# A change to a kernel

A Trainium2 kernel in Tile for eight cores. Each change is traced through the code before it is run; then its result is given, and at the end why.

## The inputs

From the reference program:

~~~python
D_MODEL = 1024
BATCH = 1
SEQ = 1024
DEPTH = 1
MEM_LEN = 256
CONV_CH = D_MODEL
CONV_K = 31
DIFF_HEADS = D_MODEL // 128
DIFF_HEAD_DIM = 64
DIFF_V_DIM = 2 * DIFF_HEAD_DIM
DIFF_WIDTH = DIFF_HEADS * DIFF_V_DIM
X_HEADS = 4
X_HEAD_DIM = D_MODEL // X_HEADS
X_WIDTH = X_HEADS * X_HEAD_DIM
N_BRANCH = 3
Q_BLOCK = 128
IN_SIZES = (
    2 * CONV_CH,
    CONV_CH,
    DIFF_WIDTH,
    DIFF_WIDTH,
    DIFF_WIDTH,
    DIFF_WIDTH,
    X_WIDTH,
    X_WIDTH,
    N_BRANCH * D_MODEL,
)
IN_COLS = sum(IN_SIZES)
IN_SPLITS = tuple(int(c) for c in np.cumsum(IN_SIZES)[:-1])
kernel_name = "hybrid_conformer_diffattn_memxattn_gated"
_drawn_inputs = setup_float32
def setup_float32(seed: int = 0) -> dict:
    key = jax.random.key(0)
    ks = jax.random.split(key, 24)
    f32 = jnp.float32
    L, D = DEPTH, D_MODEL
    def nrm(k, shape, scale):
        return jax.random.normal(k, shape, f32) * scale
    def gain(k, shape):
        return 1.0 + 0.05 * jax.random.normal(k, shape, f32)
    return {
        "x": jax.random.normal(ks[0], (BATCH, SEQ, D), f32),
        "mem": jax.random.normal(ks[1], (BATCH, MEM_LEN, D), f32),
        "norm_g": gain(ks[2], (L, D)),
        "mem_norm_g": gain(ks[3], (L, D)),
        "w_in": nrm(ks[4], (L, D, IN_COLS), D ** -0.5),
        "conv_dw": nrm(ks[5], (L, CONV_K, CONV_CH), CONV_K ** -0.5),
        "conv_dw_b": nrm(ks[6], (L, CONV_CH), 0.02),
        "conv_ln_g": gain(ks[7], (L, CONV_CH)),
        "conv_ln_b": nrm(ks[8], (L, CONV_CH), 0.02),
        "w_conv_proj": nrm(ks[9], (L, CONV_CH, D), CONV_CH ** -0.5),
        "diff_qn_g": gain(ks[10], (L, DIFF_HEAD_DIM)),
        "diff_kn_g": gain(ks[11], (L, DIFF_HEAD_DIM)),
        "lambda_q1": nrm(ks[12], (L, DIFF_HEAD_DIM), 0.1),
        "lambda_k1": nrm(ks[13], (L, DIFF_HEAD_DIM), 0.1),
        "lambda_q2": nrm(ks[14], (L, DIFF_HEAD_DIM), 0.1),
        "lambda_k2": nrm(ks[15], (L, DIFF_HEAD_DIM), 0.1),
        "diff_subln_g": gain(ks[16], (L, DIFF_V_DIM)),
        "w_diff_proj": nrm(ks[17], (L, DIFF_WIDTH, D), DIFF_WIDTH ** -0.5),
        "w_mem_kv": nrm(ks[18], (L, D, 2 * X_WIDTH), D ** -0.5),
        "x_qn_g": gain(ks[19], (L, X_HEAD_DIM)),
        "x_kn_g": gain(ks[20], (L, X_HEAD_DIM)),
        "w_x_proj": nrm(ks[21], (L, X_WIDTH, D), X_WIDTH ** -0.5),
        "w_out": nrm(ks[22], (L, D, D), D ** -0.5),
    }
def setup_float32(seed=0):
    import zlib
    import numpy as np
    out = dict(_drawn_inputs(seed))
    spreads = {}
    factors = {'mem_norm_g': 8.0,
     'conv_dw_b': 7.5,
     'conv_ln_g': 15.86,
     'conv_ln_b': 41.654,
     'diff_qn_g': 4.55,
     'diff_kn_g': 4.884,
     'lambda_q1': 3.276,
     'lambda_q2': 200.0,
     'diff_subln_g': 13.503,
     'x_qn_g': 8.0,
     'x_kn_g': 8.0}
    for name, (base, spread) in spreads.items():
        noise = np.random.default_rng([zlib.crc32(name.encode()), seed]).standard_normal(out[name].shape)
        drawn = base * np.exp(spread * noise) if base else spread * noise
        out[name] = __import__('jax').numpy.asarray(drawn.astype(out[name].dtype))
    for name, factor in factors.items():
        out[name] = (out[name] * factor).astype(out[name].dtype)
    return out
def setup_inputs():
    return {k: jnp.asarray(v).astype(jnp.bfloat16) for k, v in setup_float32(0).items()}
~~~

## The kernel

This version passes the check below.

~~~python
import numpy as np
import concourse.bass as bass
from concourse import mybir
BF = mybir.dt.bfloat16
F32 = mybir.dt.float32
H16 = mybir.dt.float16
AF = mybir.ActivationFunctionType
OP = mybir.AluOpType
AX = mybir.AxisListType
G8 = ("core_a", "core_b", "hbm")
GROUPS = [list(range(8))]
SET_N = "natural_log_exp_and_others"
SET_S = "silu_and_others"
def input_shard_spec():
    return {
        "conv_dw": (None, None, G8),
        "conv_dw_b": (None, G8),
    }
def kernel(tc, ins, outs):
    nc = tc.nc
    out = outs[0]
    ds = bass.ds
    slopes = nc.inline_tensor(
        np.repeat((2.0 ** -np.arange(1, 9)).astype(np.float32)[:, None], 128, 1), name="slopes"
    )
    with (
        tc.sbuf_pool(name="persist", bufs=1) as P,
        tc.sbuf_pool(name="work", bufs=2) as W,
        tc.psum_pool(name="psum", bufs=1) as PS,
        tc.manual_schedule(),
    ):
        def mm(dt=F32):
            return PS.tile([128, 512] if dt == F32 else [128, 1024], dt, name="mm", tag="mm", bufs=3)
        def big(dt=F32):
            return PS.tile([128, 1024] if dt == F32 else [128, 2048], dt, name="s", tag="s", bufs=2)
        pid = nc.sync.partition_id()
        hoff = (pid // 2) * 256
        c128 = pid * 128
        pe_half = nc.tensor.partition_id() % 2
        hT = P.tile([128, 2, 8, 8, 64], H16, name="hT", tag="hT")
        cin = P.tile([128, 8, 2, 128], BF, name="cin")
        xin = P.tile([128, 8, 2, 64], BF, name="xin")
        din = P.tile([128, 8, 128], BF, name="din")
        xo = P.tile([128, 1024], BF, name="xo")
        xrows = ins["x"][0].rearrange("(h t) f -> h t f", h=2)
        for h in range(2):
            nc.sync.dma_start(out=xo[64 * h:64 * h + 64], in_=xrows[h, ds(pid * 64, 64)])
        memn = P.tile([128, 2, 1024], BF, name="memn", tag="e4", bufs=2)
        nc.sync.dma_start(out=memn[:], in_=ins["mem"][0].rearrange("(b p) f -> p b f", p=128))
        win = ins["w_in"][0].rearrange("(k p) c -> p k c", p=128)
        wkv = ins["w_mem_kv"][0].rearrange("(k p) c -> p k c", p=128)
        def load_w(name, src, width=128):
            t = P.tile([128, 8, width], BF, name=name, tag=f"w{width}", bufs=7 if width == 128 else 3)
            nc.sync.dma_start(out=t[:], in_=src)
            return t
        wxk = load_w("wxk", wkv[:, :, ds(hoff, 256)], 256)
        wxv = load_w("wxv", wkv[:, :, ds(1024 + hoff, 256)], 256)
        wb = load_w("wb", win[:, :, ds(1024 + c128, 128)])
        slope = P.tile([128, 1], F32, name="slope")
        nc.sync.dma_start(out=slope[:], in_=slopes[ds(pid, 1), :].rearrange("a p -> p a"))
        ident = P.tile([128, 128], BF, name="ident")
        nc.gpsimd.memset(ident[:], 1.0)
        nc.gpsimd.affine_select(out=ident[:], in_=ident[:], compare_op=OP.is_equal, fill=0.0, base=0,
                                pattern=[[-1, 128]], channel_multiplier=1)
        idh = P.tile([128, 128], H16, name="idh")
        nc.gpsimd.tensor_copy(idh[:], ident[:])
        eps6 = P.tile([128, 1], F32, name="eps6")
        nc.gpsimd.memset(eps6[:], 1e-6)
        eps5 = P.tile([128, 1], F32, name="eps5")
        nc.gpsimd.memset(eps5[:], 1e-5)
        vec = P.tile([128, 72], F32, name="vec")
        cols = {}
        def col(key):
            return vec[:, cols[key][0]:cols[key][0] + cols[key][1]]
        def vrows(specs, base):
            n = sum(k for _, _, k, _ in specs)
            t = P.tile([n, 128], BF, name=f"vr{base}")
            r0 = 0
            for eng, key, k, srcs in specs:
                w = 128 // len(srcs)
                for j, src in enumerate(srcs):
                    eng.dma_start(out=t[r0:r0 + k, w * j:w * j + w], in_=src)
                cols[key] = (base + r0, k)
                r0 += k
            return t, n
        def vk(key):
            return [ins[key][0].rearrange("(k p) -> k p", p=128)]
        vrA, nA = vrows([(nc.scalar, "norm_g", 8, vk("norm_g")), (nc.scalar, "mem_norm_g", 8, vk("mem_norm_g")),
                         (nc.scalar, "x_kn_g", 2, vk("x_kn_g"))], 0)
        nc.scalar.preload_act_table_set(SET_N)
        vrB, nB = vrows([(nc.scalar, "conv_dw", 31, [ins["conv_dw"][0]]), (nc.scalar, "conv_dw_b", 1, vk("conv_dw_b")),
                         (nc.gpsimd, "conv_ln_g", 8, vk("conv_ln_g")), (nc.gpsimd, "conv_ln_b", 8, vk("conv_ln_b")),
                         (nc.gpsimd, "x_qn_g", 2, vk("x_qn_g")), (nc.gpsimd, "diff_subln_g", 1, vk("diff_subln_g")),
                         (nc.gpsimd, "diff_qn_g", 1, [ins["diff_qn_g"][:]] * 2),
                         (nc.gpsimd, "diff_kn_g", 1, [ins["diff_kn_g"][:]] * 2)], nA)
        o256 = P.tile([128, 128], BF, name="o256")
        nc.gpsimd.memset(o256[:], 1.0 / 256)
        ng, mg, xkg = col("norm_g"), col("mem_norm_g"), col("x_kn_g")
        def rstd(dst, src, scale, eps):
            nc.scalar.activation(dst, src, AF.Ln, bias=eps[:], scale=scale)
            nc.scalar.activation(dst, dst, AF.Exp, scale=-0.5)
        with tc.collective(
            replica_groups=GROUPS,
            shared_outs=[hT[:], cin[:], xin[:], din[:]],
            sems=6,
            stream="main",
        ) as cc:
            sems = list(cc.sems)
            def bcast(dst, src, cc=cc, sems=sems, **pat):
                s = sems.pop(0)
                inc = cc.remote_dma_broadcast_einops(dst, src, remote_sem=s, **pat)
                cc.wait_inc(s, inc, acquire=[dst])
            pv = mm(BF)
            nc.tensor.transpose(pv[:, 0:nA], vrA[:], ident[0:nA, 0:nA])
            nc.vector.tensor_copy(vec[:, 0:nA], pv[:, 0:nA])
            junk = P.tile([128, 1024], BF, name="junk", tag="vn")
            ss = P.tile([128, 1], F32, name="ss")
            xh = P.tile([128, 1024], H16, name="xh", tag="xh")
            hs = P.tile([128, 2, 8, 64], H16, name="hs")
            nc.vector.tensor_tensor_reduce(junk[:], xo[:], xo[:], 1.0, 0.0, OP.mult, OP.add, ss[:])
            rstd(ss[:], ss[:], 1.0 / 1024, eps6)
            nc.vector.tensor_scalar(xh[:], xo[:], ss[:], None, OP.mult)
            ph = mm(H16)
            for k in range(8):
                nc.tensor.transpose(ph[:, k * 128:(k + 1) * 128], xh[:, k * 128:(k + 1) * 128], idh[:])
            phv = ph[:].rearrange("p (k h t) -> p k h t", k=8, h=2)
            for h in range(2):
                nc.vector.tensor_tensor(hs[:, h], phv[:, :, h], ng.unsqueeze(2).broadcast_to([128, 8, 64]), OP.mult)
                bcast(hT[:, h], hs[:, h], repeat="R p k t -> S p R k t")
            hown = P.tile([128, 8, 2, 64], H16, name="hown")
            for h in range(2):
                nc.gpsimd.tensor_copy(hown[:, :, h], hs[:, h])
            hown = hown[:].rearrange("p k h t -> p k (h t)")
            wa = P.tile([128, 8, 128], BF, name="wa", tag="w128", bufs=7)
            nc.vector.memset(wa[:, 0, 0:1], 0.0)
            nc.sync.dma_start(out=wa[:], in_=win[:, :, ds(c128, 128)])
            wcg = load_w("wcg", win[:, :, ds(2048 + c128, 128)])
            wdg = load_w("wdg", win[:, :, ds(6144 + c128, 128)])
            wxg = load_w("wxg", win[:, :, ds(8192 + hoff, 256)], 256)
            wq = load_w("wq", win[:, :, ds(3072 + c128, 128)])
            wk = load_w("wk", win[:, :, ds(4096 + c128, 128)])
            wv = load_w("wv", win[:, :, ds(5120 + c128, 128)])
            wxq = load_w("wxq", win[:, :, ds(7168 + hoff, 256)], 256)
            def load_big(src, n):
                t = P.tile([128, 8, 512], BF, name="wbig", tag="wbig", bufs=6)
                nc.sync.dma_start(out=t[:], in_=src[:, :, n * 512:(n + 1) * 512])
                return t
            wm = [[load_big(win[:, :, 9216 + 1024 * i:10240 + 1024 * i], n) for n in range(2)] for i in range(3)]
            wp = {(key, n): load_big(ins[key][0].rearrange("(k p) c -> p k c", p=128), n)
                  for key in ("w_conv_proj", "w_x_proj", "w_diff_proj", "w_out") for n in range(2)}
            mh = P.tile([128, 2, 1024], H16, name="mh", tag="e4", bufs=2)
            mT = P.tile([128, 8, 256], H16, name="mT", tag="e4", bufs=2)
            mss = P.tile([128, 2], F32, name="mss")
            junk2 = P.tile([128, 1024], BF, name="junk2", tag="kT")
            for b in range(2):
                nc.scalar.activation(junk2[:], memn[:, b], AF.Square, accum_out=mss[:, b:b + 1])
            rstd(mss[:], mss[:], 1.0 / 1024, eps6)
            pm = big(H16)
            for b in range(2):
                nc.vector.tensor_scalar(mh[:, b], memn[:, b], mss[:, b:b + 1], None, OP.mult)
            for k in range(8):
                for b in range(2):
                    nc.tensor.transpose(pm[:, k * 256 + b * 128:k * 256 + (b + 1) * 128],
                                        mh[:, b, k * 128:(k + 1) * 128], idh[:])
            for k in range(8):
                src = pm[:, k * 256:(k + 1) * 256]
                if k % 2:
                    nc.vector.tensor_scalar(mT[:, k], src, mg[:, k:k + 1], None, OP.mult)
                else:
                    nc.scalar.activation(mT[:, k], src, AF.Copy, scale=mg[:, k:k + 1])
            def norm256(pss, n, gcol, dst):
                pn = mm()
                for d in range(2):
                    sq = W.tile([128, 512], BF, name="sq")
                    nc.scalar.activation(sq[:, :n], pss[d], AF.Square)
                    nc.tensor.matmul(pn[:, :n], lhsT=o256[:], rhs=sq[:, :n], start=d == 0, stop=d == 1)
                rr = W.tile([128, 512], F32, name="rr")
                rstd(rr[:, :n], pn[:, :n], 1.0, eps6)
                for d in range(2):
                    nc.vector.scalar_tensor_tensor(dst[:, d], pss[d], gcol[:, d:d + 1], rr[:, :n], OP.mult, OP.mult)
            xkT = P.tile([128, 2, 256], H16, name="xkT")
            xvn = P.tile([128, 2, 256], BF, name="xvn")
            pk = mm()
            for d in range(2):
                for k in range(8):
                    nc.tensor.matmul(pk[:, d * 256:(d + 1) * 256], lhsT=wxk[:, k, d * 128:(d + 1) * 128],
                                     rhs=mT[:, k], start=k == 0, stop=k == 7)
            pvv = mm()
            for b in range(2):
                for k in range(8):
                    nc.tensor.matmul(pvv[:, b * 256:(b + 1) * 256], lhsT=mT[:, k, b * 128:(b + 1) * 128],
                                     rhs=wxv[:, k], start=k == 0, stop=k == 7)
            norm256([pk[:, 0:256], pk[:, 256:512]], 256, xkg, xkT)
            nc.vector.tensor_copy(xvn[:].rearrange("p a b -> p (a b)"), pvv[:])
            pv2 = mm(BF)
            nc.tensor.transpose(pv2[:, 0:nB], vrB[:], ident[0:nB, 0:nB])
            nc.vector.tensor_copy(vec[:, nA:nA + nB], pv2[:, 0:nB])
            cb, lng, lnb, kg = col("conv_dw_b"), col("conv_ln_g"), col("conv_ln_b"), col("diff_kn_g")
            xqg = P.tile([128, 2], F32, name="xqg")
            sg, qg = P.tile([128, 1], F32, name="sg"), P.tile([128, 1], F32, name="qg")
            dwb = P.tile([128, 31], F32, name="dwb")
            nc.vector.tensor_scalar(dwb[:], col("conv_dw"), 0.5, None, OP.mult)
            nc.vector.tensor_scalar(qg[:], col("diff_qn_g"), -0.125, None, OP.mult)
            nc.vector.tensor_scalar(xqg[:], col("x_qn_g"), 1.0 / 16, None, OP.mult)
            nc.vector.tensor_scalar(sg[:], col("diff_subln_g"), 0.8, None, OP.mult)
            u = P.tile([128, 30 + 1024], BF, name="u")
            nc.gpsimd.memset(u[:, 0:30], 0.0)
            bo = P.tile([128, 128], BF, name="bo")
            nc.gpsimd.memset(bo[:], 0.0)
            nc.gpsimd.memset(bo[0:64, 0:64], 1.0 / 64)
            nc.gpsimd.memset(bo[64:128, 64:128], 1.0 / 64)
            o128 = P.tile([128, 128], BF, name="o128")
            nc.gpsimd.memset(o128[:], 1.0 / 128)
            o1k = P.tile([128, 128], BF, name="o1k")
            nc.gpsimd.memset(o1k[:], 1.0 / 1024)
            qz = P.tile([128, 2, 1024], H16, name="qz", tag="qz")
            nc.gpsimd.memset(qz[64:128, 0], 0.0)
            nc.gpsimd.memset(qz[0:64, 1], 0.0)
            lam4 = P.tile([128, 4, 64], BF, name="lam4")
            for i, nm in enumerate(("lambda_q1", "lambda_k1", "lambda_q2", "lambda_k2")):
                nc.gpsimd.dma_start(out=lam4[:, i], in_=ins[nm][0].partition_broadcast(128))
            diagw = P.tile([128, 31, 128], BF, name="diagw")
            for k in range(31):
                nc.gpsimd.tensor_scalar(diagw[:, k], ident[:], dwb[:, k:k + 1], 1.0, OP.mult, OP.mult)
            biasT = P.tile([128, 1024], F32, name="biasT")
            nc.gpsimd.iota(biasT[:], pattern=[[-1, 1024]], base=896, channel_multiplier=1,
                           allow_small_or_imprecise_dtypes=True)
            nc.gpsimd.tensor_scalar(biasT[:], biasT[:], slope[:], 0.0, OP.mult, OP.add)
            nc.gpsimd.affine_select(out=biasT[:], in_=biasT[:], compare_op=OP.is_ge, fill=1e30, base=896,
                                    pattern=[[-1, 1024]], channel_multiplier=1)
            def proj(w, h, ps):
                for k in range(8):
                    nc.tensor.matmul(ps, lhsT=w[:, k], rhs=hT[:, h, :, k, :], start=k == 0, stop=k == 7)
                return ps
            nc.scalar.preload_act_table_set(SET_S)
            cpk = P.tile([128, 8, 2, 128], BF, name="cpk")
            cpv = cpk[:].rearrange("p s c (h t) -> p s c h t", h=2)
            dgs = P.tile([128, 1024], BF, name="dgs")
            xgs = P.tile([128, 2, 512], BF, name="xgs")
            ths = []
            for h in range(2):
                ps = proj(wb, h, mm()[:])
                th = W.tile([128, 512], BF, name="th", tag="g", bufs=2)
                nc.scalar.activation(th[:], ps, AF.Tanh, scale=0.5)
                ths.append(th)
            for h in range(2):
                ps = proj(wa, h, mm()[:])
                nc.vector.scalar_tensor_tensor(u[:, 30 + h * 512:30 + (h + 1) * 512], ths[h][:], 1.0, ps, OP.add, OP.mult)
            for h in range(2):
                ps = proj(wcg, h, mm()[:])
                nc.scalar.activation(cpv[:, :, 1, h, :], ps.rearrange("p (s t) -> p s t", s=8), AF.Silu)
            for h in range(2):
                ps = proj(wdg, h, mm()[:])
                nc.scalar.activation(dgs[:, h * 512:(h + 1) * 512], ps, AF.Silu)
            def xproj(w, d, ps):
                for k in range(8):
                    nc.tensor.matmul(ps, lhsT=w[:, k, d * 128:(d + 1) * 128],
                                     rhs=hT[:, ds(pe_half, 1), :, k, :].rearrange("p a r t -> p (a r) t"),
                                     start=k == 0, stop=k == 7)
                return ps
            for d in range(2):
                ps = xproj(wxg, d, mm()[:])
                nc.scalar.activation(xgs[:, d], ps, AF.Silu)
            nc.scalar.preload_act_table_set(SET_N)
            lj = P.tile([128, 64], F32, name="lj")
            ld = P.tile([128, 2], F32, name="ld")
            for i in range(2):
                nc.vector.tensor_tensor_reduce(lj[:], lam4[:, 2 * i], lam4[:, 2 * i + 1], 1.0, 0.0, OP.mult, OP.add,
                                               ld[:, i:i + 1])
            nc.scalar.activation(ld[:], ld[:], AF.Exp)
            nlam = P.tile([128, 1], F32, name="nlam")
            nc.vector.tensor_tensor(nlam[:], ld[:, 1:2], ld[:, 0:1], OP.subtract)
            nc.vector.tensor_scalar(nlam[:], nlam[:], -0.2, None, OP.add)
            kT = P.tile([128, 1024], H16, name="kT", tag="kT")
            vn = P.tile([128, 8, 128], BF, name="vn", tag="vn")
            sqs = {}
            def qk_a(w, h, ps):
                proj(w, h, ps)
                sq = W.tile([128, 512], BF, name="sq")
                nc.scalar.activation(sq[:], ps, AF.Square)
                return sq
            def qk_b(isq, h, ps, sq):
                sl = slice(h * 512, (h + 1) * 512)
                pn = mm()
                nc.tensor.matmul(pn[:], lhsT=bo[:], rhs=sq[:], start=True, stop=True)
                rr = W.tile([128, 512], F32, name="rr")
                rstd(rr[:], pn[:], 1.0, eps6)
                if isq:
                    for m in range(2):
                        p = slice(64 * m, 64 * m + 64)
                        nc.vector.scalar_tensor_tensor(qz[p, m, sl], ps[p, :], qg[p, :], rr[p, :], OP.mult, OP.mult)
                else:
                    nc.vector.scalar_tensor_tensor(kT[:, sl], ps, kg, rr[:], OP.mult, OP.mult)
            def v_a(hv):
                ps = proj(wv, hv, mm()[:])
                vt = W.tile([128, 512], BF, name="sq")
                nc.scalar.activation(vt[:], ps, AF.Copy)
                return vt
            def v_b(hv, vt):
                pt = mm(BF)
                for b in range(4):
                    nc.tensor.transpose(pt[:, b * 128:(b + 1) * 128], vt[:, b * 128:(b + 1) * 128], ident[:])
                nc.vector.tensor_copy(vn[:, 4 * hv:4 * hv + 4].rearrange("p a b -> p (a b)"), pt[:, 0:512])
            pq, pk2 = big(), big()
            todo = [(wq, True, 0, pq[:, 0:512]), (wk, False, 0, pk2[:, 0:512]),
                    (wq, True, 1, pq[:, 512:]), (wk, False, 1, pk2[:, 512:])]
            prev = None
            for w, isq, h, ps in todo:
                sq = qk_a(w, h, ps)
                if prev:
                    qk_b(*prev)
                prev = (isq, h, ps, sq)
            vt0 = v_a(0)
            qk_b(*prev)
            vt1 = v_a(1)
            v_b(0, vt0)
            convp = {}
            def conv_part(h, k0, k1):
                if k0 == 0:
                    convp[h] = mm()
                ps = convp[h]
                for k in range(k0, k1):
                    nc.tensor.matmul(ps[:], lhsT=diagw[:, k], rhs=u[:, h * 512 + k:h * 512 + k + 512],
                                     start=k == 0, stop=k == 30)
                if k1 == 31:
                    nc.scalar.activation(cpv[:, :, 0, h, :], ps[:].rearrange("p (s t) -> p s t", s=8),
                                         AF.Identity, bias=cb)
                    if h == 1:
                        bcast(cin[:], cpk[:], rearrange="R p S c t -> S p R c t")
            xqT = P.tile([128, 2, 512], H16, name="xqT")
            xqp = {}
            def xq_part(d):
                xqp[d] = xproj(wxq, d, mm()[:])
                if d == 1:
                    norm256([xqp[0], xqp[1]], 512, xqg, xqT)
            xact = P.tile([128, 8, 2, 64], BF, name="xact")
            pT = P.tile([128, 2, 512], BF, name="pT", tag="pT")
            mst = {}
            def mem_S(b2):
                ps = mm()
                mx = W.tile([128, 2], F32, name="mx")
                l = W.tile([128, 2], F32, name="l")
                r = W.tile([128, 2], F32, name="r")
                pe = W.tile([128, 2, 256], BF, name="pe")
                pd = W.tile([128, 2, 128], BF, name="pd")
                for bb in range(2):
                    b = 2 * b2 + bb
                    for d in range(2):
                        nc.tensor.matmul(ps[:, bb * 256:(bb + 1) * 256], lhsT=xqT[:, d, b * 128:(b + 1) * 128],
                                         rhs=xkT[:, d], start=d == 0, stop=d == 1)
                nc.vector.tensor_reduce(mx[:], ps[:].rearrange("p (a b) -> p a b", a=2), AX.X, OP.max, negate=True)
                for bb in range(2):
                    nc.scalar.activation(pe[:, bb], ps[:, bb * 256:(bb + 1) * 256], AF.Exp,
                                         bias=mx[:, bb:bb + 1], accum_out=l[:, bb:bb + 1])
                nc.vector.reciprocal(r[:], l[:])
                for bb in range(2):
                    nc.vector.tensor_scalar(pd[:, bb], ident[:], r[:, bb:bb + 1], None, OP.mult)
                mst[b2] = (pe, pd)
            def mem_P(b2):
                pe, pd = mst[b2]
                pt = mm()
                for bb in range(2):
                    for kb in range(2):
                        nc.tensor.matmul(pt[:, kb * 256 + bb * 128:kb * 256 + (bb + 1) * 128],
                                         lhsT=pe[:, bb, kb * 128:(kb + 1) * 128], rhs=pd[:, bb],
                                         start=True, stop=True)
                nc.scalar.activation(pT[:, :, b2 * 256:(b2 + 1) * 256],
                                     pt[:].rearrange("p (a b) -> p a b", a=2), AF.Copy)
            def mem_V():
                for d in range(2):
                    ps = mm()
                    for kb in range(2):
                        nc.tensor.matmul(ps[:], lhsT=xvn[:, kb, d * 128:(d + 1) * 128], rhs=pT[:, kb],
                                         start=kb == 0, stop=kb == 1)
                    nc.vector.tensor_tensor(xact[:, :, d, :], ps[:].rearrange("p (s t) -> p s t", s=8),
                                            xgs[:, d].rearrange("p (s t) -> p s t", s=8), OP.mult)
                bcast(xin[:], xact[:], rearrange="R p S d t -> S p R d t")
            mraw = P.tile([128, 3, 1024], BF, name="mraw")
            def merge(i, n, on_act):
                ps = mm()
                for k in range(8):
                    nc.tensor.matmul(ps[:], lhsT=hown[:, k], rhs=wm[i][n][:, k], start=k == 0, stop=k == 7)
                dst = mraw[:, i, n * 512:(n + 1) * 512]
                if on_act:
                    nc.scalar.activation(dst, ps[:], AF.Copy)
                else:
                    nc.vector.tensor_copy(dst, ps[:])
            c1 = P.tile([128, 8, 128], F32, name="c1", tag="e4", bufs=2)
            cq = P.tile([128, 8, 128], BF, name="cq", tag="xh")
            lst = P.tile([128, 3, 128], F32, name="lst")
            def ln_a():
                nc.scalar.activation(cq[:], cin[:, :, 0], AF.Square)
            def ln_b():
                ps = mm()
                for r in range(8):
                    nc.tensor.matmul(ps[:, 0:128], lhsT=o1k[:], rhs=cin[:, r, 0], start=r == 0, stop=r == 7)
                for r in range(8):
                    nc.tensor.matmul(ps[:, 128:256], lhsT=o1k[:], rhs=cq[:, r], start=r == 0, stop=r == 7)
                nc.vector.tensor_copy(lst[:, 0], ps[:, 0:128])
                nc.vector.tensor_tensor(lst[:, 1], lst[:, 0], lst[:, 0], OP.mult)
                nc.vector.tensor_tensor(lst[:, 1], ps[:, 128:256], lst[:, 1], OP.subtract)
                nc.vector.tensor_scalar(lst[:, 1], lst[:, 1], 0.0, None, OP.max)
                rstd(lst[:, 1], lst[:, 1], 1.0, eps5)
                g = nc.gpsimd
                g.tensor_tensor(c1[:], cin[:, :, 0], lst[:, 0:1].broadcast_to([128, 8, 128]), OP.subtract)
                g.tensor_tensor(c1[:], c1[:], lst[:, 1:2].broadcast_to([128, 8, 128]), OP.mult)
                g.tensor_tensor(c1[:], c1[:], lng.unsqueeze(2).broadcast_to([128, 8, 128]), OP.mult)
                g.tensor_tensor(c1[:], c1[:], lnb.unsqueeze(2).broadcast_to([128, 8, 128]), OP.add)
            oT = P.tile([128, 1024], BF, name="oT")
            dact = P.tile([128, 8, 2, 64], BF, name="dact")
            ops_ = [None]
            st = {}
            def att_A(i):
                nk = 128 * (i + 1)
                mn = W.tile([128, 2], F32, name="mn")
                l = W.tile([128, 2], F32, name="al")
                pm = []
                for m in range(2):
                    ps = big()
                    for c in range(0, nk, 512):
                        n = min(512, nk - c)
                        nc.tensor.matmul(ps[:, c:c + n], lhsT=qz[:, m, i * 128:(i + 1) * 128], rhs=kT[:, c:c + n],
                                         start=True, stop=True)
                    sb = W.tile([128, 1024], F32, name="sb", tag="sb")
                    nc.vector.tensor_tensor_reduce(sb[:, :nk], ps[:, :nk], biasT[:, 1024 - nk:], 1.0, 3e38,
                                                   OP.add, OP.min, mn[:, m:m + 1])
                    pb = W.tile([128, 1024], BF, name=f"pb{m}")
                    nc.scalar.activation(pb[:, :nk], sb[:, :nk], AF.Exp, scale=-1.0, bias=mn[:, m:m + 1],
                                         accum_out=l[:, m:m + 1])
                    pm.append(pb)
                st[i] = [pm, l]
            def att_B(i):
                nk = 128 * (i + 1)
                pm, l = st[i]
                r = W.tile([128, 2], F32, name="ar")
                nc.vector.reciprocal(r[:], l[:])
                nc.vector.tensor_tensor(r[:, 1:2], r[:, 1:2], nlam[:], OP.mult)
                a = W.tile([128, 1024], BF, name="t2")
                nc.vector.tensor_scalar(a[:, :nk], pm[1][:, :nk], r[:, 1:2], None, OP.mult)
                nc.vector.scalar_tensor_tensor(a[:, :nk], pm[0][:, :nk], r[:, 0:1], a[:, :nk], OP.mult, OP.add)
                st[i].append(a)
            def att_C(i):
                a = st[i][2]
                pt = mm(BF)
                for j in range(i + 1):
                    nc.tensor.transpose(pt[:, j * 128:(j + 1) * 128], a[:, j * 128:(j + 1) * 128], ident[:])
                aT = W.tile([128, 8, 128], BF, name="aT")
                nc.scalar.activation(aT[:, :i + 1], pt[:, :128 * (i + 1)].rearrange("p (j q) -> p j q", q=128), AF.Copy)
                st[i].append(aT)
            def att_D(i):
                aT = st[i][3]
                if i % 4 == 0:
                    ops_[0] = PS.tile([128, 512], F32, name="po", tag="po", bufs=1)
                po = ops_[0]
                for j in range(i + 1):
                    nc.tensor.matmul(po[:, (i % 4) * 128:(i % 4 + 1) * 128], lhsT=vn[:, j], rhs=aT[:, j],
                                     start=j == 0, stop=j == i)
            def att_N(h):
                sl = slice(h * 512, (h + 1) * 512)
                po = ops_[0]
                sq = W.tile([128, 512], BF, name="sq")
                nc.scalar.activation(sq[:], po[:], AF.Square)
                pn = mm()
                nc.tensor.matmul(pn[:], lhsT=o128[:], rhs=sq[:], start=True, stop=True)
                rr = W.tile([128, 512], F32, name="rr")
                rstd(rr[:], pn[:], 1.0, eps6)
                nc.vector.scalar_tensor_tensor(oT[:, sl], po[:], sg[:], rr[:], OP.mult, OP.mult)
                nc.vector.tensor_tensor(dact[:, :, h, :], oT[:, sl].rearrange("p (s t) -> p s t", s=8),
                                        dgs[:, sl].rearrange("p (s t) -> p s t", s=8), OP.mult)
                if h == 1:
                    bcast(din[:], dact[:].rearrange("p s h t -> p s (h t)"), rearrange="R p S t -> S p R t")
            fill = {
                (0, 0): [lambda: v_b(1, vt1), lambda: conv_part(0, 0, 8)], (0, 1): [lambda: conv_part(0, 8, 16)],
                (1, 0): [lambda: conv_part(0, 16, 24)], (1, 1): [lambda: conv_part(0, 24, 31)],
                (2, 0): [lambda: conv_part(1, 0, 8)], (2, 1): [lambda: conv_part(1, 8, 16)],
                (3, 0): [lambda: conv_part(1, 16, 24)], (3, 1): [lambda: conv_part(1, 24, 31)],
                (4, 0): [lambda: xq_part(0)], (4, 1): [lambda: xq_part(1)],
                (5, 0): [lambda: mem_S(0), lambda: merge(0, 0, True), lambda: mem_S(1)],
                (5, 1): [lambda: mem_P(0), ln_a, lambda: mem_P(1)],
                (6, 0): [lambda: merge(0, 1, True), mem_V],
                (6, 1): [lambda: merge(1, 0, False), ln_b],
                (7, 0): [lambda: merge(1, 1, True)],
                (7, 1): [lambda: merge(2, 0, False)],
                (8, 0): [lambda: merge(2, 1, True)],
                (8, 1): [],
            }
            for i in range(9):
                if i < 8:
                    att_A(i)
                if i > 0:
                    att_B(i - 1)
                for f in fill[i, 0]:
                    f()
                if i > 0:
                    att_C(i - 1)
                for f in fill[i, 1]:
                    f()
                if i > 0:
                    att_D(i - 1)
                if i in (4, 8):
                    att_N(i // 4 - 1)
            nc.scalar.preload_act_table_set(SET_S)
            cact = P.tile([128, 8, 128], BF, name="cact")
            nc.scalar.activation(c1[:], c1[:], AF.Silu)
            nc.vector.tensor_tensor(cact[:], c1[:], cin[:, :, 1], OP.mult)
            for i in range(3):
                nc.scalar.activation(mraw[:, i], mraw[:, i], AF.Tanh, scale=0.5)
            xiv = P.tile([128, 4, 2, 2, 64], BF, name="xiv", tag="pT")
            for h in range(2):
                nc.gpsimd.tensor_copy(xiv[:, :, :, h], xin[:].rearrange("p (j h) d t -> p j h d t", h=2)[:, :, h])
            xiv = xiv[:].rearrange("p j d h t -> p (j d) (h t)")
            acts = {
                "w_conv_proj": [cact[:, r] for r in range(8)],
                "w_x_proj": [xiv[:, k] for k in range(8)],
                "w_diff_proj": [din[:, r] for r in range(8)],
            }
            ya = P.tile([128, 2, 512], F32, name="ya", tag="e4", bufs=2)
            yt = W.tile([128, 2, 512], F32, name="yt", tag="sb")
            yb = P.tile([128, 1024], BF, name="yb", tag="kT")
            for key, mi in (("w_conv_proj", 0), ("w_x_proj", 2), ("w_diff_proj", 1)):
                for n in range(2):
                    sl = slice(n * 512, (n + 1) * 512)
                    ps = mm()
                    for k in range(8):
                        nc.tensor.matmul(ps[:], lhsT=acts[key][k], rhs=wp[key, n][:, k], start=k == 0, stop=k == 7)
                    first = key == "w_conv_proj"
                    dst = ya[:, n] if first else yt[:, n]
                    nc.vector.scalar_tensor_tensor(dst, mraw[:, mi, sl], 1.0, ps[:], OP.add, OP.mult)
                    if key == "w_x_proj":
                        nc.vector.tensor_tensor(ya[:, n], ya[:, n], yt[:, n], OP.add)
                    elif key == "w_diff_proj":
                        nc.vector.tensor_tensor(yb[:, sl], ya[:, n], yt[:, n], OP.add)
        yT = P.tile([128, 8, 128], BF, name="yT", tag="qz")
        for n in range(2):
            pt = mm(BF)
            for j in range(4):
                k = 4 * n + j
                nc.tensor.transpose(pt[:, j * 128:(j + 1) * 128], yb[:, k * 128:(k + 1) * 128], ident[:])
            nc.scalar.activation(yT[:, 4 * n:4 * n + 4], pt[:, 0:512].rearrange("p (j q) -> p j q", q=128), AF.Copy)
        oact = P.tile([128, 2, 512], BF, name="oact", tag="vn")
        oall = P.tile([128, 2, 8, 512], BF, name="oall", tag="hT")
        outv = out[0].rearrange("(h r t) f -> h t r f", h=2, r=8)
        with tc.collective(replica_groups=GROUPS, shared_outs=[oall[:]], sems=2, stream="outs") as cc2:
            sems2 = list(cc2.sems)
            for n in range(2):
                ps = mm()
                for k in range(8):
                    nc.tensor.matmul(ps[:], lhsT=yT[:, k], rhs=wp["w_out", n][:, k], start=k == 0, stop=k == 7)
                nc.vector.scalar_tensor_tensor(oact[:, n], ps[:], 0.5, xo[:, n * 512:(n + 1) * 512], OP.mult, OP.add)
                bcast(oall[:, n], oact[:, n], cc2, sems2, repeat="R p f -> S p R f")
                for h in range(2):
                    nc.sync.dma_start(out=outv[h, :, :, n * 512:(n + 1) * 512], in_=oall[64 * h:64 * h + 64, n])
~~~

## The check

Each version is built for the chip and then run in the instruction-level simulator with its race detector on. The run must end, and the outputs must be finite and agree with the reference within bounds. A version can fail by a data race, a semaphore race, a deadlock, NaN or inf, wrong values, a read of memory that it has not written, or a refusal by the build. The simulator fills memory that was never written with NaN and refuses most reads of bytes that still belong to an earlier tile. Tile gives a tile its slot at its first write; tiles of one tag take their slots in the order in which the code first writes them, while other ready work may be reordered; a deadlock over slots is found when the kernel is built.

## Change 1, to the kernel above

~~~diff
--- before.py
+++ after.py
@@ -147,7 +147,7 @@
                 return t
             wm = [[load_big(win[:, :, 9216 + 1024 * i:10240 + 1024 * i], n) for n in range(2)] for i in range(3)]
             wp = {(key, n): load_big(ins[key][0].rearrange("(k p) c -> p k c", p=128), n)
-                  for key in ("w_conv_proj", "w_x_proj", "w_diff_proj", "w_out") for n in range(2)}
+                  for key in ("w_x_proj", "w_conv_proj", "w_diff_proj", "w_out") for n in range(2)}
             mh = P.tile([128, 2, 1024], H16, name="mh", tag="e4", bufs=2)
             mT = P.tile([128, 8, 256], H16, name="mT", tag="e4", bufs=2)
             mss = P.tile([128, 2], F32, name="mss")
@@ -180,18 +180,21 @@
                     nc.vector.scalar_tensor_tensor(dst[:, d], pss[d], gcol[:, d:d + 1], rr[:, :n], OP.mult, OP.mult)
             xkT = P.tile([128, 2, 256], H16, name="xkT")
             xvn = P.tile([128, 2, 256], BF, name="xvn")
-            pk = mm()
-            for d in range(2):
-                for k in range(8):
-                    nc.tensor.matmul(pk[:, d * 256:(d + 1) * 256], lhsT=wxk[:, k, d * 128:(d + 1) * 128],
-                                     rhs=mT[:, k], start=k == 0, stop=k == 7)
-            pvv = mm()
-            for b in range(2):
-                for k in range(8):
-                    nc.tensor.matmul(pvv[:, b * 256:(b + 1) * 256], lhsT=mT[:, k, b * 128:(b + 1) * 128],
-                                     rhs=wxv[:, k], start=k == 0, stop=k == 7)
-            norm256([pk[:, 0:256], pk[:, 256:512]], 256, xkg, xkT)
-            nc.vector.tensor_copy(xvn[:].rearrange("p a b -> p (a b)"), pvv[:])
+            xkr = W.tile([128, 512], F32, name="xkr", tag="sb")
+            def mem_k():
+                pk = mm()
+                for d in range(2):
+                    for k in range(8):
+                        nc.tensor.matmul(pk[:, d * 256:(d + 1) * 256], lhsT=wxk[:, k, d * 128:(d + 1) * 128],
+                                         rhs=mT[:, k], start=k == 0, stop=k == 7)
+                nc.vector.tensor_copy(xkr[:], pk[:])
+            def mem_v():
+                pvv = mm()
+                for b in range(2):
+                    for k in range(8):
+                        nc.tensor.matmul(pvv[:, b * 256:(b + 1) * 256], lhsT=mT[:, k, b * 128:(b + 1) * 128],
+                                         rhs=wxv[:, k], start=k == 0, stop=k == 7)
+                nc.vector.tensor_copy(xvn[:].rearrange("p a b -> p (a b)"), pvv[:])
             pv2 = mm(BF)
             nc.tensor.transpose(pv2[:, 0:nB], vrB[:], ident[0:nB, 0:nB])
             nc.vector.tensor_copy(vec[:, nA:nA + nB], pv2[:, 0:nB])
@@ -243,6 +246,7 @@
                 th = W.tile([128, 512], BF, name="th", tag="g", bufs=2)
                 nc.scalar.activation(th[:], ps, AF.Tanh, scale=0.5)
                 ths.append(th)
+                (mem_k, mem_v)[h]()
             for h in range(2):
                 ps = proj(wa, h, mm()[:])
                 nc.vector.scalar_tensor_tensor(u[:, 30 + h * 512:30 + (h + 1) * 512], ths[h][:], 1.0, ps, OP.add, OP.mult)
@@ -281,7 +285,7 @@
                 return sq
             def qk_b(isq, h, ps, sq):
                 sl = slice(h * 512, (h + 1) * 512)
-                pn = mm()
+                pn = PS.tile([128, 512], F32, name="po", tag="po", bufs=1)
                 nc.tensor.matmul(pn[:], lhsT=bo[:], rhs=sq[:], start=True, stop=True)
                 rr = W.tile([128, 512], F32, name="rr")
                 rstd(rr[:], pn[:], 1.0, eps6)
@@ -301,11 +305,11 @@
                 for b in range(4):
                     nc.tensor.transpose(pt[:, b * 128:(b + 1) * 128], vt[:, b * 128:(b + 1) * 128], ident[:])
                 nc.vector.tensor_copy(vn[:, 4 * hv:4 * hv + 4].rearrange("p a b -> p (a b)"), pt[:, 0:512])
-            pq, pk2 = big(), big()
-            todo = [(wq, True, 0, pq[:, 0:512]), (wk, False, 0, pk2[:, 0:512]),
-                    (wq, True, 1, pq[:, 512:]), (wk, False, 1, pk2[:, 512:])]
+            todo = [(wq, True, 0, lambda: big()[:, 0:512]), (wk, False, 0, lambda: big()[:, 0:512]),
+                    (wq, True, 1, lambda: mm()[:]), (wk, False, 1, lambda: mm()[:])]
             prev = None
-            for w, isq, h, ps in todo:
+            for w, isq, h, alloc in todo:
+                ps = alloc()
                 sq = qk_a(w, h, ps)
                 if prev:
                     qk_b(*prev)
@@ -410,17 +414,24 @@
             dact = P.tile([128, 8, 2, 64], BF, name="dact")
             ops_ = [None]
             st = {}
-            def att_A(i):
+            def att_S(i):
                 nk = 128 * (i + 1)
-                mn = W.tile([128, 2], F32, name="mn")
-                l = W.tile([128, 2], F32, name="al")
-                pm = []
+                pss = []
                 for m in range(2):
                     ps = big()
                     for c in range(0, nk, 512):
                         n = min(512, nk - c)
                         nc.tensor.matmul(ps[:, c:c + n], lhsT=qz[:, m, i * 128:(i + 1) * 128], rhs=kT[:, c:c + n],
                                          start=True, stop=True)
+                    pss.append(ps)
+                st[i] = [pss]
+            def att_X(i):
+                nk = 128 * (i + 1)
+                mn = W.tile([128, 2], F32, name="mn")
+                l = W.tile([128, 2], F32, name="al")
+                pm = []
+                for m in range(2):
+                    ps = st[i][0][m]
                     sb = W.tile([128, 1024], F32, name="sb", tag="sb")
                     nc.vector.tensor_tensor_reduce(sb[:, :nk], ps[:, :nk], biasT[:, 1024 - nk:], 1.0, 3e38,
                                                    OP.add, OP.min, mn[:, m:m + 1])
@@ -469,26 +480,39 @@
                                         dgs[:, sl].rearrange("p (s t) -> p s t", s=8), OP.mult)
                 if h == 1:
                     bcast(din[:], dact[:].rearrange("p s h t -> p s (h t)"), rearrange="R p S t -> S p R t")
+            cact = P.tile([128, 8, 128], BF, name="cact")
+            xiv = P.tile([128, 8, 128], BF, name="xiv", tag="pT")
+            acts = {"w_conv_proj": cact, "w_x_proj": xiv, "w_diff_proj": din}
+            pps = {}
+            def x_gather():
+                for h in range(2):
+                    nc.gpsimd.tensor_copy(
+                        xiv[:].rearrange("p (j d) (h t) -> p j d h t", d=2, h=2)[:, :, :, h],
+                        xin[:].rearrange("p (j h) d t -> p j h d t", h=2)[:, :, h])
+            def pproj(key, n):
+                ps = big()[:, 0:512] if key == "w_x_proj" else mm()[:]
+                for k in range(8):
+                    nc.tensor.matmul(ps, lhsT=acts[key][:, k], rhs=wp[key, n][:, k], start=k == 0, stop=k == 7)
+                pps[key, n] = ps
+            L = lambda f, *a: (lambda: f(*a))
             fill = {
-                (0, 0): [lambda: v_b(1, vt1), lambda: conv_part(0, 0, 8)], (0, 1): [lambda: conv_part(0, 8, 16)],
-                (1, 0): [lambda: conv_part(0, 16, 24)], (1, 1): [lambda: conv_part(0, 24, 31)],
-                (2, 0): [lambda: conv_part(1, 0, 8)], (2, 1): [lambda: conv_part(1, 8, 16)],
-                (3, 0): [lambda: conv_part(1, 16, 24)], (3, 1): [lambda: conv_part(1, 24, 31)],
-                (4, 0): [lambda: xq_part(0)], (4, 1): [lambda: xq_part(1)],
-                (5, 0): [lambda: mem_S(0), lambda: merge(0, 0, True), lambda: mem_S(1)],
-                (5, 1): [lambda: mem_P(0), ln_a, lambda: mem_P(1)],
-                (6, 0): [lambda: merge(0, 1, True), mem_V],
-                (6, 1): [lambda: merge(1, 0, False), ln_b],
-                (7, 0): [lambda: merge(1, 1, True)],
-                (7, 1): [lambda: merge(2, 0, False)],
-                (8, 0): [lambda: merge(2, 1, True)],
-                (8, 1): [],
+                (0, 0): [L(v_b, 1, vt1), L(norm256, [xkr[:, 0:256], xkr[:, 256:512]], 256, xkg, xkT), L(xq_part, 0), L(xq_part, 1)], (0, 1): [],
+                (1, 0): [L(merge, 0, 0, True)], (1, 1): [L(merge, 0, 1, False)],
+                (2, 0): [L(conv_part, 0, 0, 8), L(mem_S, 0)], (2, 1): [L(conv_part, 0, 8, 16), L(mem_S, 1)],
+                (3, 0): [L(conv_part, 0, 16, 24), L(mem_P, 0)], (3, 1): [L(conv_part, 0, 24, 31), L(mem_P, 1)],
+                (4, 0): [L(conv_part, 1, 0, 8), mem_V], (4, 1): [L(conv_part, 1, 8, 16)],
+                (5, 0): [L(conv_part, 1, 16, 24)], (5, 1): [L(conv_part, 1, 24, 31)],
+                (6, 0): [L(merge, 1, 0, True)], (6, 1): [L(merge, 1, 1, False), ln_a],
+                (7, 0): [L(merge, 2, 0, True), ln_b], (7, 1): [L(merge, 2, 1, False)],
+                (8, 0): [x_gather, L(pproj, "w_x_proj", 0)], (8, 1): [L(pproj, "w_x_proj", 1)],
             }
             for i in range(9):
                 if i < 8:
-                    att_A(i)
+                    att_S(i)
                 if i > 0:
                     att_B(i - 1)
+                if i < 8:
+                    att_X(i)
                 for f in fill[i, 0]:
                     f()
                 if i > 0:
@@ -500,36 +524,27 @@
                 if i in (4, 8):
                     att_N(i // 4 - 1)
             nc.scalar.preload_act_table_set(SET_S)
-            cact = P.tile([128, 8, 128], BF, name="cact")
             nc.scalar.activation(c1[:], c1[:], AF.Silu)
             nc.vector.tensor_tensor(cact[:], c1[:], cin[:, :, 1], OP.mult)
-            for i in range(3):
+            for i in (2, 0, 1):
                 nc.scalar.activation(mraw[:, i], mraw[:, i], AF.Tanh, scale=0.5)
-            xiv = P.tile([128, 4, 2, 2, 64], BF, name="xiv", tag="pT")
-            for h in range(2):
-                nc.gpsimd.tensor_copy(xiv[:, :, :, h], xin[:].rearrange("p (j h) d t -> p j h d t", h=2)[:, :, h])
-            xiv = xiv[:].rearrange("p j d h t -> p (j d) (h t)")
-            acts = {
-                "w_conv_proj": [cact[:, r] for r in range(8)],
-                "w_x_proj": [xiv[:, k] for k in range(8)],
-                "w_diff_proj": [din[:, r] for r in range(8)],
-            }
             ya = P.tile([128, 2, 512], F32, name="ya", tag="e4", bufs=2)
             yt = W.tile([128, 2, 512], F32, name="yt", tag="sb")
             yb = P.tile([128, 1024], BF, name="yb", tag="kT")
-            for key, mi in (("w_conv_proj", 0), ("w_x_proj", 2), ("w_diff_proj", 1)):
+            def combine(key, mi, n):
+                sl = slice(n * 512, (n + 1) * 512)
+                first = key == "w_x_proj"
+                dst = ya[:, n] if first else yt[:, n]
+                nc.vector.scalar_tensor_tensor(dst, mraw[:, mi, sl], 1.0, pps[key, n], OP.add, OP.mult)
+                if key == "w_conv_proj":
+                    nc.vector.tensor_tensor(ya[:, n], ya[:, n], yt[:, n], OP.add)
+                elif key == "w_diff_proj":
+                    nc.vector.tensor_tensor(yb[:, sl], ya[:, n], yt[:, n], OP.add)
+            for key, mi in (("w_x_proj", 2), ("w_conv_proj", 0), ("w_diff_proj", 1)):
                 for n in range(2):
-                    sl = slice(n * 512, (n + 1) * 512)
-                    ps = mm()
-                    for k in range(8):
-                        nc.tensor.matmul(ps[:], lhsT=acts[key][k], rhs=wp[key, n][:, k], start=k == 0, stop=k == 7)
-                    first = key == "w_conv_proj"
-                    dst = ya[:, n] if first else yt[:, n]
-                    nc.vector.scalar_tensor_tensor(dst, mraw[:, mi, sl], 1.0, ps[:], OP.add, OP.mult)
-                    if key == "w_x_proj":
-                        nc.vector.tensor_tensor(ya[:, n], ya[:, n], yt[:, n], OP.add)
-                    elif key == "w_diff_proj":
-                        nc.vector.tensor_tensor(yb[:, sl], ya[:, n], yt[:, n], OP.add)
+                    if key != "w_x_proj":
+                        pproj(key, n)
+                    combine(key, mi, n)
         yT = P.tile([128, 8, 128], BF, name="yT", tag="qz")
         for n in range(2):
             pt = mm(BF)
~~~

### Trace

Step 1. The hunks in order.
- `wp` dict order: x before conv; tag `wbig`, 6 slots, sync queue.
- `pk`/`pvv` become `mem_k`/`mem_v`. K is copied into `xkr` (work tag `sb`, 2 slots, F32 [128,512]), and the `norm256` call for K leaves this place.
- `(mem_k, mem_v)[h]()` goes into the `wb` loop; tag `mm`.
- `pn` in `qk_b` uses tag `po`, 1 slot.
- `todo` allocates late: two `big`, two `mm`.
- `att_A` splits into `att_S` (scores, tag `s`) and `att_X` (reduce, exp).
- `cact`, `xiv` (tag `pT`), `acts`, `x_gather` and `pproj` move up; `fill` is rewritten.
- The loop runs S, B, X.
- The tail becomes `combine`, with x first and tanh order 2, 0, 1.

Step 2. `wbig`. Could a load wait for a slot whose release lies behind that load? The first six loads are wm00 to wm21. The merges run in order (0,0), (0,1), (1,0), (1,1), (2,0), (2,1), at trips 1, 1, 6, 6, 7, 7. So x0 and x1 follow wm00 and wm01, c0 and c1 follow wm10 and wm11, and d0 and d1 follow wm20 and wm21. `w_out` 0 and 1 need x0 and x1 back, and those are read at (8,0) and (8,1). No merge needs a wp tile. Had the dict kept conv first, the first release would have come later than the first use; the reorder matches use order.

Step 3. Tag `w256`, three slots: wxk, wxv, wxg, then wxq. The wxq load waits on sync until `mem_k` or `mem_v` has read its weights. Behind it on sync sit the wbig loads. Does anything ahead of `mem_k` need those? On PE, `proj(wb, 0)` needs wb, loaded early, and hT from `bcast(hT[:, h], ...)`. `mem_k` needs mT and wxk. The next user of wxq is `xq_part` at (0,0). There is no cycle. Tag `w128` has seven tiles for seven slots, unchanged.

Step 4. mT lives longer in `e4` (2 slots): memn, mh, mT, c1, ya. mT takes memn's slot after `mh[:, b]` is computed. mT's last read is now in `mem_v`. The next `e4` writer is c1 in `ln_b` at (7,0), and ya comes in the tail. Both slots are free of mT and mh by then.

Step 5. `xkr` in `sb`. It is written by `nc.vector.tensor_copy(xkr[:], pk[:])` and last read by `norm256`, the second entry of fill (0,0), which is issued after `att_X(0)`. `att_X(0)` writes two `sb` tiles. For m=0 the free slot is taken. For m=1 the question is which slot it waits for. If slots went strictly round, it would want xkr's; the DVE reduce for m=1 would then stand in front of the DVE `scalar_tensor_tensor` that releases xkr, which is a deadlock.

The passing code settles which rule holds. There xq0, `att_C(3)`'s pt, xq1 and then `norm256`'s pn are four `mm` tiles over three slots, and xq0 is read after pn by `scalar_tensor_tensor(dst[:, d], pss[d], ...)`. A strict round would have handed pn the slot of xq0 and hung. So a freed slot serves, and m=1 takes the one that m=0's exp releases: the reduce of m=0 and `activation(pb[:, :nk], sb[:, :nk], AF.Exp` both precede it. This costs overlap, not progress.

Step 6. Are xkr's bytes all written? `mem_k` copies all 512 columns, both d halves being complete groups of eight matmuls. `norm256` reads 0:256 and 256:512. As F32 in SBUF, xkr is legal for ScalarE Square and as the first input beside `rr`, with both starting at partition 0. `xkg` sits in vec columns filled from `pv`. Ln, Exp and Square run after `preload_act_table_set(SET_N)`. xkT is done before `mem_S(0)` at (2,0).

Step 7. `mm` (3) in the projection phase. `wb` trip 0: ps freed by tanh, pk freed by the DVE copy; trip 1 the same with pvv. Then q1 and k1 are held, and `qk_b(q1)` runs before `v_a(0)`. At `v_a(0)` k1 and v0 are live. After `qk_b(k1)`, `v_a(1)` and `v_b(0)` find space. In (0,0): `v_b` pt, pn of K, then xq0, xq1 and pn, exactly three live. convp now starts at trip 2, so it is not a fourth. Worked out in time, that fits.

Step 8. `po` for pn. Four uses, each `matmul(pn)` and then the Ln that reads it, all before `att_D(0)` writes its `po`. Later trips never call `qk_b`. `att_D(0..3)` hold one tile, `att_N(0)` at trip 4 reads it, and `att_D(4)` comes at trip 5. PSUM totals 3 + 4 + 1 = 8 banks.

Step 9. `sq` (2 slots): sq(q0), sq(k0), release by `qk_b(q0)`, and so on; vt0 and vt1 follow. vt1 survives to fill (0,0), where `v_b(1, vt1)` precedes `norm256`. Had K's norm come first, its two sq tiles would have shared one slot at most; the order avoids even that.

Step 10. `att_S`/`att_X`. `st[i] = [pss]`, then `st[i][0][m]` is read, and the unchanged end `st[i] = [pm, l]` replaces it. `att_B(i-1)` unpacks st[i-1], already replaced in the previous trip. In trip 0, S takes both `s` tiles, which q0 and k0 released through `qk_b`. In trip 4, S(4) waits for the reduces of X(3), issued a trip earlier. In trip 7 the same. pb0/pb1, mn and al have two slots each, and `att_B(i-1)` is issued before X(i) writes, so no reader is stranded.

Step 11. Fill, trips 2 to 7. convp(0) spans trips 2 and 3 and convp(1) trips 4 and 5, beside short-lived mem and `att_C` tiles. mem_S(0) and mem_S(1) fill both pe/pd slots; mem_P reads them at trip 3. mem_V at (4,0) reads the whole of pT. `ln_a` at (6,1) follows the cin broadcast in `conv_part(1, 24, 31)` at (5,1). The broadcast order becomes hT0, hT1, xin, cin, din. Each call pops its own semaphore, five of six, and all cores run the same order, so a count cannot be met by another broadcast. Which engine executes `wait_inc` is not printed; no send depends on a later one's arrival.

Step 12. Trip 8. xiv takes `pT`'s slot after mem_V. `xiv` viewed as (j d)(h t), fixed h, gives p j d t; `xin` viewed as (j h) d t gives p j d t too. The old tile had the same layout. `pproj("w_x_proj", n)` takes both `s` tiles, free after X(7). They stay until `combine`, and no later `big()` exists. GpSimd touches SBUF only there, as the Trainium skill's PSUM page requires.

Step 13. Tail. ya = x term; yt = conv term, ya += yt; yt = diff term, yb = ya + yt. mraw indices 2, 0, 1 match keys x, conv, diff, as before. cact is written by DVE before the conv `pproj` reads it; `din` is acquired by its broadcast. A changed sum order moves at most fp32 rounding.

Step 14. Forecast. No fault was followed to an end. The riskiest new access is `xkr` held in one `sb` slot across `att_X(0)`; it closes on the exp that frees m=0's slot, given free-slot assignment shown by xq0/pn. Next is `mm` exactly full in (0,0). A pass is expected, with slot deadlock as the remaining doubt.

Verdict before the run: it passes the check (chance of passing: 86 in 100).

### Result

The version passed the check.

## Why change 1 passed

A near version deadlocked:

~~~text
concourse.bass_interp.DeadlockException: Deadlock detected!
Tile wbig_215 (needed by I-216, InstDMACopy from kernel.py::146) is waiting for a slot of tag 'wbig' (without tag= or offset=, a tile's tag is its name) of pool 'persist' (bufs=6); all of that tag's slots are held by wbig_203, wbig_205, wbig_207, wbig_209, wbig_211, wbig_213.
Tile sq_582 (needed by I-583, InstActivation from kernel.py::175) is waiting for a slot of tag 'sq' (without tag= or offset=, a tile's tag is its name) of pool 'work' (bufs=2); all of that tag's slots are held by sq_562, sq_579.
If the tiles on a line above must be live at the same time, raise bufs= for their tag or give some of them another tag.
[cut]
~~~

From that version to this one:

~~~diff
--- before.py
+++ after.py
@@ -318,5 +318,4 @@
             qk_b(*prev)
             vt1 = v_a(1)
-            norm256([xkr[:, 0:256], xkr[:, 256:512]], 256, xkg, xkT)
             v_b(0, vt0)
             convp = {}
@@ -498,5 +497,5 @@
             L = lambda f, *a: (lambda: f(*a))
             fill = {
-                (0, 0): [L(v_b, 1, vt1), L(xq_part, 0), L(xq_part, 1)], (0, 1): [],
+                (0, 0): [L(v_b, 1, vt1), L(norm256, [xkr[:, 0:256], xkr[:, 256:512]], 256, xkg, xkT), L(xq_part, 0), L(xq_part, 1)], (0, 1): [],
                 (1, 0): [L(merge, 0, 0, True)], (1, 1): [L(merge, 0, 1, False)],
                 (2, 0): [L(conv_part, 0, 0, 8), L(mem_S, 0)], (2, 1): [L(conv_part, 0, 8, 16), L(mem_S, 1)],
~~~

The tightest place is tag `sq` in pool `work`, two slots. `v_a` and `norm256` both draw from it. When `v_a(1)` has issued, `vt0` and `vt1` fill both slots; each is freed only by the transposes in `v_b(0, vt0)` and `v_b(1, vt1)`.

This version issues `v_b(0, vt0)` and then, first in fill `(0, 0)`, `v_b(1, vt1)`. Only then comes `norm256` on `xkr`, so its `sq` tiles find released slots.

In the near version `norm256` stood between `v_a(1)` and `v_b(0, vt0)`. Its first Square needs a slot; the PE matmul reading that `sq` is issued ahead of the transposes that would free one. The message names `sq_582`, needed by the InstActivation I-583 from line 175, the Square in `norm256`, with both slots held by `sq_562` and `sq_579`, which are `vt0` and `vt1`: in code order they are the last two `sq` tiles before that call, and nothing issued ahead of it reads them. The `wbig_215` line is a consequence: the six held `wm` tiles are read only by merges, which stand behind the blocked matmul on the PE.

The deciding rule is that a tile waits at its first write for a slot whose release may not be issued behind that wait. The slot rule is in the message and the check's text; the order is in the code under `tc.manual_schedule()`. The build found the cycle, so no program reached a chip.

The trace in hindsight. The deciding step was 9: "`v_b(1, vt1)` precedes `norm256`". Its aside that K's norm placed first would share "one slot at most" holds only after `v_b(0, vt0)`; before that call no slot is free, the near version's case. Step 14 ranked `xkr` and `mm` above this place.

False is step 2's "the first release would have come later than the first use": the first merge releases a slot at trip 1, the first `wp` use is at `(8, 0)`, and all six merges end by trip 7 in either dict order.

Step 5 inferred free-slot assignment from the base kernel's four `mm` tiles over three slots; the pass agrees. Step 11's doubt over `wait_inc` closes: by default it executes nothing, and later accesses to acquired buffers wait.

To carry over. When a helper that takes tiles of a small shared tag is moved in a manually scheduled kernel, list which tiles of that tag are live at the new place and check that each release is issued before the helper's first write needs it.
